# A change to a kernel

A Trainium2 kernel in Tile. Each change is traced through the code before it is run; then its result is given, and at the end why.

## The inputs

From the reference program:

~~~python
D_MODEL = 1024
BATCH = 1
SEQ = 512
DEPTH = 1
CHUNK = 64
Q_BLOCK = 128
N_MEM = 256
EPS = 1e-6
SSD_HEADS = 16
SSD_HEAD_DIM = 64
SSD_D_INNER = SSD_HEADS * SSD_HEAD_DIM
SSD_GROUPS = 4
SSD_STATE = 128
SSD_CONV = 4
SSD_XBC = SSD_D_INNER + 2 * SSD_GROUPS * SSD_STATE
MLA_HEADS = 16
MLA_Q_RANK = 384
MLA_KV_RANK = 256
MLA_NOPE = 64
MLA_ROPE = 32
MLA_V = 64
ROPE_THETA = 10000.0
MIX_WIDTH = SSD_D_INNER + MLA_HEADS * MLA_V
IN_SSD = SSD_D_INNER + SSD_XBC + SSD_HEADS
IN_MLA = MLA_Q_RANK + MLA_KV_RANK + MLA_ROPE
IN_WIDTH = IN_SSD + IN_MLA
MEM_HEADS = 4
MEM_HEAD_DIM = D_MODEL // MEM_HEADS
D_FF = 2816
FFN_CONV = 3
kernel_name = "hybrid_ssd_mla_memory_convffn_block"
~~~

The reference program's inputs, by name, type and shape:

~~~text
x: float32 [1, 512, 1024]
mem: float32 [1, 256, 1024]
positions: int32 [1, 512]
norm_mix_w: float32 [1, 1024]
w_in: float32 [1, 1024, 3760]
ssd_conv_w: float32 [1, 4, 2048]
ssd_conv_b: float32 [1, 2048]
ssd_dt_bias: float32 [1, 16]
ssd_a_log: float32 [1, 16]
ssd_d: float32 [1, 16]
ssd_norm_w: float32 [1, 1024]
mla_q_norm_w: float32 [1, 384]
mla_w_q_up: float32 [1, 384, 1536]
mla_kv_norm_w: float32 [1, 256]
mla_w_kv_up: float32 [1, 256, 2048]
w_out: float32 [1, 2048, 1024]
norm_memx_w: float32 [1, 1024]
norm_mem_w: float32 [1, 1024]
w_mem_q: float32 [1, 1024, 1024]
w_mem_k: float32 [1, 1024, 1024]
w_mem_v: float32 [1, 1024, 1024]
w_mem_o: float32 [1, 1024, 1024]
norm_ffn_w: float32 [1, 1024]
w_ffn_up: float32 [1, 1024, 5632]
ffn_conv_w: float32 [1, 3, 5632]
ffn_conv_b: float32 [1, 5632]
w_ffn_down: float32 [1, 2816, 1024]
norm_final_w: float32 [1024]
~~~

## The kernel

This version passes the check below.

~~~python
from contextlib import ExitStack
import numpy as np
import concourse.bass as bass
import concourse.tile as tile
from concourse import mybir
from concourse._compat import with_exitstack
F32 = mybir.dt.float32
F32R = mybir.dt.float32r
I32 = mybir.dt.int32
AF = mybir.ActivationFunctionType
ALU = mybir.AluOpType
AX = mybir.AxisListType
P = 128
T = 512
NT = T // P
D = 1024
KD = D // P
EPS = 1e-6
SSD_H, SSD_G, SSD_N = 16, 4, 128
HPG = SSD_H // SSD_G
GW = 256
MLA_H, QR, KVR, NOPE, ROPE, VD = 16, 384, 256, 64, 32, 64
QH = NOPE + ROPE
KROWS = QH + NT
C_X, C_B, C_C, C_DT = 1024, 2048, 2560, 3072
LATW = SSD_H + QR + KVR + ROPE
MEM_H, MEM_D, NMEM = 4, 256, 256
FF = 2816
FM = FF // P
MASK_NEG = -float(2 ** 100)
NCONST = 6 * P
def shape_constants():
    t = np.arange(P)[:, None]
    l = np.arange(P)[None, :]
    cen = ((t > 63) & (t <= l)).astype(np.float32) - ((t > l) & (t <= 63))
    c = np.concatenate([t == l, t <= l, cen, t <= l, t > l, np.ones((P, P))], axis=1).astype(np.float32)
    m = np.zeros((NT, 2, T), np.float32)
    for j in range(NT):
        m[j, 0, j * P:j * P + 64] = 1.0
        m[j, 1, j * P + 64:(j + 1) * P] = MASK_NEG
    f = np.array([np.float32(1.0) / np.float32(np.float64(10000.0) ** np.float64(np.float32(i) / np.float32(ROPE)))
                  for i in range(0, ROPE, 2)], np.float32).reshape(1, ROPE // 2)
    return c, m, f
def two_pi_parts():
    rest, parts = 2.0 * np.pi, []
    for _ in range(3):
        e = int(np.floor(np.log2(rest))) - 11
        p = np.floor(rest / 2.0 ** e) * 2.0 ** e
        parts.append(float(p))
        rest -= p
    return parts
@with_exitstack
def tile_block(ctx, tc, x, mem, positions, norm_mix_w, w_in, ssd_conv_w, ssd_conv_b, ssd_dt_bias,
               ssd_a_log, ssd_d, ssd_norm_w, mla_q_norm_w, mla_w_q_up, mla_kv_norm_w, mla_w_kv_up,
               w_out, norm_memx_w, norm_mem_w, w_mem_q, w_mem_k, w_mem_v, w_mem_o, norm_ffn_w,
               w_ffn_up, ffn_conv_w, ffn_conv_b, w_ffn_down, norm_final_w, consts, masks, inv_freq,
               out):
    nc = tc.nc
    PS = bass.MemoryType.PSUM
    base = ctx.enter_context(tc.tile_pool(name="base", bufs=1))
    psum = ctx.enter_context(tc.tile_pool(name="psum", bufs=1, space=PS))
    dram = ctx.enter_context(tc.tile_pool(name="dram", bufs=1, space=bass.MemoryType.DRAM))
    def bank(tag, bufs):
        return psum.tile([P, 512], F32, name=tag, tag=tag, bufs=bufs)
    def acc_bank():
        return bank("acc", 3)
    def tr_bank():
        return bank("tr", 2)
    def s_bank():
        return bank("s", 2)
    def pv_bank():
        return bank("pv", 1)
    def f32(ap):
        return ap.bitcast(F32)
    def split(hi, lo, src, scale=None):
        if scale is None:
            first = nc.scalar.copy(hi, src)
            nc.vector.tensor_tensor(lo, src, f32(hi), ALU.subtract)
            return first.ins
        else:
            nc.scalar.activation(hi, src, AF.Copy, scale=scale)
            nc.vector.scalar_tensor_tensor(lo, src, scale, f32(hi), ALU.mult, ALU.subtract)
    def mm3(acc, lhs, rhs, first, last):
        (lh, ll), (rh, rl) = lhs, rhs
        nc.tensor.matmul(acc, lhsT=lh, rhs=rh, start=first, stop=False)
        nc.tensor.matmul(acc, lhsT=lh, rhs=rl, start=False, stop=False)
        nc.tensor.matmul(acc, lhsT=ll, rhs=rh, start=False, stop=last)
    def tsl(t):
        return slice(t * P, (t + 1) * P)
    cst = base.tile([P, 2 * P], F32, name="cst")
    ident, tril = cst[:, 0:P], cst[:, P:2 * P]
    neg_half = base.tile([P, 1], F32, name="neg_half")
    nc.vector.memset(neg_half, -0.5)
    def transpose(dst, src):
        n = src.shape[0]
        nc.tensor.transpose(dst, src, ident[:n, :n])
    def row_tile(r, src):
        n = r.shape[-1]
        nc.sync.dma_start(r, src.broadcast_to([P, n]))
        return r
    def k4(shape, name, dt=F32):
        return base.tile(list(shape), dt, name=name, tag="k4", bufs=13)
    def k1(shape, name, dt=F32):
        return base.tile(list(shape), dt, name=name, tag="k1", bufs=8)
    def kx(shape, name, dt=F32):
        return base.tile(list(shape), dt, name=name, tag="kx", bufs=1)
    def small(shape, name, bufs=4, dt=F32):
        return base.tile(shape, dt, name=name, tag=name, bufs=bufs)
    def rstd_of(ss, n, tag=""):
        ms = small([P, 1], "ms" + tag, 2 if tag else 4)
        nc.vector.tensor_scalar(ms, ss, 1.0 / n, EPS, ALU.mult, ALU.add)
        rs = small([P, 1], "rs" + tag, 2 if tag else 4)
        nc.gpsimd.tensor_tensor(rs, ms, neg_half, ALU.pow)
        return rs
    def wload(src, a, b):
        raw = base.tile([P, a, b], F32, name="wr", tag="wr", bufs=3)
        nc.sync.dma_start(raw, src)
        return raw
    def wsplit(raw, pool=False):
        _, a, b = raw.shape
        hi = base.tile([P, a, b], F32R, name="wh", tag="wh", bufs=4)
        lo = base.tile([P, a, b], F32R, name="wl", tag="wl", bufs=4)
        if pool:
            nc.scalar.copy(hi, raw)
            nc.vector.tensor_tensor(lo[:, 0:a // 2], raw[:, 0:a // 2], f32(hi[:, 0:a // 2]), ALU.subtract)
            nc.gpsimd.tensor_tensor(lo[:, a // 2:], raw[:, a // 2:], f32(hi[:, a // 2:]), ALU.subtract)
        else:
            split(hi, lo, raw)
        return hi, lo
    def wpage(src, a, b):
        return wsplit(wload(src, a, b))
    def wcols(w, c0, n, k0=0):
        v = w[k0:k0 + D, c0:c0 + n].rearrange("(k p) c -> p k c", p=P)
        if n == P:
            hi, lo = wpage(v, KD, n)
            return [(hi[:, 4 * j:4 * j + 4], lo[:, 4 * j:4 * j + 4]) for j in range(2)]
        return [wpage(v[:, 4 * j:4 * j + 4], 4, n) for j in range(2)]
    def fm_pass(acc, pages, m, act, n0, n1):
        for k in range(KD):
            hi, lo = pages[k // 4]
            mm3(acc[:, n0:n1], (hi[:, k % 4, tsl(m)], lo[:, k % 4, tsl(m)]),
                (act[0][:, k, n0:n1], act[1][:, k, n0:n1]), k == 0, k == KD - 1)
    def gemm_fm(pages, m, act, n, evac):
        acc = acc_bank()[:, :n]
        fm_pass(acc, pages, m, act, 0, n)
        evac(acc)
    def gemm_tm(pages, t, act, n, evac):
        ah, al = act
        acc = acc_bank()[:, :n]
        for k in range(KD):
            hi, lo = pages[k // 4]
            mm3(acc, (ah[:, k, tsl(t)], al[:, k, tsl(t)]), (hi[:, k % 4], lo[:, k % 4]), k == 0, k == KD - 1)
        evac(acc)
    def sq_part(src, ss, junk):
        nc.scalar.activation(junk, src, AF.Square, accum_out=ss)
    def ss_total(parts):
        ss = small([P, 1], "ss")
        nc.vector.tensor_reduce(ss, parts, axis=AX.X, op=ALU.add)
        return ss
    def norm_T(xn, src, wrow, hi, lo, t, ss=None):
        if ss is None:
            ss = small([P, 1], "ss")
            nc.scalar.activation(xn, src, AF.Square, accum_out=ss)
        rs = rstd_of(ss, D)
        for j in range(2):
            h = slice(512 * j, 512 * (j + 1))
            nc.vector.scalar_tensor_tensor(xn[:, h], src[:, h], rs, wrow[:, h], ALU.mult, ALU.mult)
            ps = tr_bank().rearrange("p (k t) -> p k t", k=4)
            for k in range(4):
                transpose(ps[:, k], xn[:, tsl(4 * j + k)])
            split(hi[:, 4 * j:4 * j + 4, tsl(t)], lo[:, 4 * j:4 * j + 4, tsl(t)], ps)
    def act_pair(tag, shape=(P, KD, T)):
        return [base.tile(list(shape), F32R, name=f"{tag}{i}", tag=f"{tag}{i}", bufs=1) for i in "hl"]
    def page(name):
        return base.tile([P, 2, T], F32R, name=name, tag="L", bufs=5)
    hT = act_pair("A")
    fcw = base.tile([P, 3, 2 * FM], F32, name="fcw")
    fcb = base.tile([P, 2 * FM], F32, name="fcb")
    scw = base.tile([P, 4, 16], F32, name="scw")
    scb = base.tile([P, 16], F32, name="scb")
    cosb = base.tile([P, NT, ROPE], F32, name="cosb")
    sinb = base.tile([P, NT, ROPE], F32, name="sinb")
    dt = base.tile([P, NT, SSD_H], F32, name="dt")
    dec = base.tile([P, 3, NT, SSD_H], F32, name="dec")
    cenT = base.tile([P, NT, SSD_H], F32, name="cenT")
    drow = base.tile([P, SSD_H], F32, name="drow")
    acT = dram.tile([NT, SSD_H, P], F32, name="acT")
    memT_d = dram.tile([P, 2, KD, NMEM], F32, name="memT_d")
    x1_d = dram.tile([NT, P, D], F32, name="x1_d")
    H2 = ROPE // 2
    latx = kx([P, 13 * 256], "lat")
    lat = latx[:, 0:NT * LATW].rearrange("p (t c) -> p t c", t=NT)
    def lat_units(c0, n):
        box = {}
        def unit(t):
            if t == 0 and c0:
                box["p"] = wcols(w_in[0], C_DT + c0, n)
            gemm_tm(box["p"], t, hT, n, lambda a: nc.scalar.copy(lat[:, t, c0:c0 + n], a))
        return [lambda t=t: unit(t) for t in range(NT)], box
    if True:
        lat0, lat0_box = lat_units(0, 256)
        nw = k4([1, D], "nw")
        nc.sync.dma_start(nw, norm_mix_w)
        xt = [k4([P, D], "x") for t in range(NT)]
        for h in range(2):
            nc.sync.dma_start(xt[0][:, 512 * h:512 * (h + 1)], x[0, tsl(0), 512 * h:512 * (h + 1)])
        nc.sync.dma_start(ident, consts[:, 0:P])
        raws = [wload(w_in[0][512 * j:512 * (j + 1), C_DT:C_DT + 256].rearrange("(k p) c -> p k c", p=P), 4, 256)
                for j in range(2)]
        for t in range(1, NT):
            nc.sync.dma_start(xt[t], x[0, tsl(t), :])
        nc.sync.dma_start(tril, consts[:, P:2 * P])
        ones = k1([1, P], "ones")
        nc.vector.memset(ones, 1.0)
        wrow = []
        start = tc.manual_schedule(engines={mybir.EngineType.Activation, mybir.EngineType.DVE})
        start.__enter__()
        for h in range(2):
            wrow.append(s_bank())
            nc.tensor.matmul(wrow[h], lhsT=ones, rhs=nw[:, 512 * h:512 * (h + 1)], start=True, stop=True)
        xns = [k4([P, D], "xn") for _ in range(NT)]
        ss0 = k1([P, 2], "ss0")
        for h in range(2):
            nc.scalar.activation(xns[0][:, 512 * h:512 * (h + 1)], xt[0][:, 512 * h:512 * (h + 1)], AF.Square,
                                 accum_out=ss0[:, h:h + 1])
        sst = [ss_total(ss0)]
        rstd = {0: rstd_of(ss_total(ss0), D)}
        ps_ = {}
        def sq(t):
            ss = small([P, 1], "ss")
            nc.scalar.activation(xns[t], xt[t], AF.Square, accum_out=ss)
            rstd[t] = rstd_of(ss, D)
        def tr(t):
            for j in range(2):
                h = slice(512 * j, 512 * (j + 1))
                nc.vector.scalar_tensor_tensor(xns[t][:, h], xt[t][:, h], rstd[t], wrow[j], ALU.mult, ALU.mult)
                ps = ps_[t, j] = tr_bank().rearrange("p (k t) -> p k t", k=4)
                for k in range(4):
                    transpose(ps[:, k], xns[t][:, tsl(4 * j + k)])
        def ev(t):
            for j in range(2):
                last = split(hT[0][:, 4 * j:4 * j + 4, tsl(t)], hT[1][:, 4 * j:4 * j + 4, tsl(t)], ps_[t, j])
            return last
        pages = lat0_box["p"] = []
        tr(0)
        pages.append(wsplit(raws[0], True))
        pages.append(wsplit(raws[1], True))
        ev(0)
        sq(1)
        sq(2)
        tr(1)
        lat0[0]()
        ev(1)
        tr(2)
        sq(3)
        ev(2)
        lat0[1]()
        tr(3)
        last = ev(3)
        lat0[2]()
        lat0[3]()
        start.__exit__(None, None, None)
        dcst = k4([P, 4 * P], "dcst")
        nc.sync.dma_start(dcst, consts[:, 2 * P:])
        nc.sync.dma_start(drow, ssd_d.broadcast_to([P, SSD_H]))
        W = NT * SSD_H
        dtw = k4([P, 16, 64], "dtw")
        bias = row_tile(dtw[:, 0, 0:SSD_H], ssd_dt_bias)
        alog = row_tile(dtw[:, 0, 16:16 + SSD_H], ssd_a_log)
        ea = dtw[:, 0, 32:32 + SSD_H]
        nc.scalar.activation(ea, alog, AF.Exp)
        nc.vector.tensor_scalar(ea, ea, -1.0, None, ALU.mult)
        dt_n = iter(range(1, 16))
        def dt_tile(name):
            return dtw[:, next(dt_n)].rearrange("p (t h) -> p t h", t=NT)
        u = dt_tile("u")
        nc.vector.tensor_tensor(u, lat[:, :, 0:SSD_H], bias.unsqueeze(1).broadcast_to([P, NT, SSD_H]), ALU.add)
        e = dt_tile("e")
        nc.vector.scalar_tensor_tensor(e, u, -1.0, u, ALU.mult, ALU.min)
        nc.scalar.activation(e, e, AF.Exp)
        den = dt_tile("den")
        nc.vector.tensor_scalar(den, e, 2.0, None, ALU.add)
        nc.vector.reciprocal(den, den)
        sv = dt_tile("sv")
        nc.vector.tensor_tensor(sv, e, den, ALU.mult)
        s2 = dt_tile("s2")
        nc.vector.tensor_tensor(s2, sv, sv, ALU.mult)
        ser = dt_tile("ser")
        nc.vector.tensor_scalar(ser, s2, 1.0 / 19, None, ALU.mult)
        for i in range(17, 2, -2):
            nc.vector.scalar_tensor_tensor(ser, ser, 1.0 / i, s2, ALU.add, ALU.mult)
        nc.vector.tensor_tensor(sv, sv, sv, ALU.add)
        nc.vector.scalar_tensor_tensor(ser, ser, 1.0, sv, ALU.add, ALU.mult)
        nc.vector.scalar_tensor_tensor(dt, u, 0.0, ser, ALU.max, ALU.add)
        adt = dt_tile("adt")
        nc.vector.tensor_tensor(adt, dt, ea.unsqueeze(1).broadcast_to([P, NT, SSD_H]), ALU.mult)
        adt2 = adt.rearrange("p t h -> p (t h)")
        cen = dcst[:, 0:P]
        ps = s_bank()
        nc.tensor.matmul(ps[0:W, 0:P], lhsT=adt2, rhs=cen, start=True, stop=True)
        act_ = k1([W, P], "acT_sb")
        nc.vector.tensor_copy(act_, ps[0:W, 0:P])
        nc.sync.dma_start(acT.rearrange("t h l -> (t h) l"), act_)
        ps = s_bank()
        nc.tensor.matmul(ps[:, 0:W], lhsT=cen, rhs=adt2, start=True, stop=True)
        nc.vector.tensor_copy(cenT.rearrange("p t h -> p (t h)"), ps[:, 0:W])
        ps = s_bank()
        for i in range(3):
            nc.tensor.matmul(ps[:, i * W:(i + 1) * W], lhsT=dcst[:, tsl(i + 1)], rhs=adt2, start=True, stop=True)
        nc.scalar.activation(dec.rearrange("p i t h -> p (i t h)"), ps[:, 0:3 * W], AF.Exp)
        cw = k4([16, 5, P], "cw")
        nc.sync.dma_start(cw[:, 0:4], ssd_conv_w[0].rearrange("k (m p) -> m k p", p=P))
        nc.sync.dma_start(cw[:, 4], ssd_conv_b[0].rearrange("(m p) -> m p", p=P))
        ps = tr_bank()
        for k in range(5):
            transpose(ps[:, k * 16:(k + 1) * 16], cw[:, k])
        nc.vector.tensor_scalar(scw.rearrange("p k m -> p (k m)"), ps[:, 0:64], 0.5, None, ALU.mult)
        nc.vector.tensor_scalar(scb, ps[:, 64:80], 0.5, None, ALU.mult)
        fw = k4([2 * FM, 4, P], "fw")
        nc.sync.dma_start(fw[:, 0:3], ffn_conv_w[0].rearrange("k (m p) -> m k p", p=P))
        nc.sync.dma_start(fw[:, 3], ffn_conv_b[0].rearrange("(m p) -> m p", p=P))
        ps = tr_bank()
        psv = ps[:, 0:4 * 2 * FM].rearrange("p (k m) -> p k m", k=4)
        for k in range(4):
            transpose(psv[:, k], fw[:, k])
        nc.vector.tensor_scalar(fcw[:, :, 0:FM], psv[:, 0:3, 0:FM], 0.5, None, ALU.mult)
        nc.vector.tensor_copy(fcw[:, :, FM:], psv[:, 0:3, FM:])
        nc.vector.tensor_scalar(fcb[:, 0:FM], psv[:, 3, 0:FM], 0.5, None, ALU.mult)
        nc.vector.tensor_copy(fcb[:, FM:], psv[:, 3, FM:])
        rot = k4([P, 6, 64], "rot")
        pi_ = rot[:, 5, 0:NT].bitcast(I32)
        nc.sync.dma_start(pi_, positions[0].rearrange("(t p) -> p t", p=P))
        pf = rot[:, 0, 0:NT]
        nc.vector.tensor_copy(pf, pi_)
        fr = row_tile(rot[:, 0, 16:16 + H2], inv_freq)
        ang, kk, klo = (rot[:, i].rearrange("p (t f) -> p t f", t=NT) for i in (1, 2, 3))
        nc.vector.tensor_tensor(ang, pf.unsqueeze(2).broadcast_to([P, NT, H2]),
                                fr.unsqueeze(1).broadcast_to([P, NT, H2]), ALU.mult)
        magic = float(3 * 2 ** 22)
        nc.vector.tensor_scalar(kk, ang, float(1.0 / (2 * np.pi)), magic, ALU.mult, ALU.add)
        nc.vector.tensor_scalar(kk, kk, magic, None, ALU.subtract)
        khi = rot[:, 4].rearrange("p (t f) -> p t f", t=NT).bitcast(F32R)
        split(khi, klo, kk)
        for part in two_pi_parts():
            nc.vector.scalar_tensor_tensor(ang, f32(khi), -part, ang, ALU.mult, ALU.add)
            nc.vector.scalar_tensor_tensor(ang, klo, -part, ang, ALU.mult, ALU.add)
        lim = float(np.float32(3.1415925))
        nc.vector.tensor_scalar(ang, ang, -lim, lim, ALU.max, ALU.min)
        nc.vector.scalar_tensor_tensor(kk, ang, -1.0, ang, ALU.mult, ALU.min)
        nc.vector.tensor_scalar(kk, kk, float(np.pi / 2), None, ALU.add)
        nc.scalar.activation(sinb[:, :, H2:], ang, AF.Sin)
        nc.scalar.activation(cosb[:, :, 0:H2], kk, AF.Sin)
        nc.vector.tensor_copy(cosb[:, :, H2:], cosb[:, :, 0:H2])
        nc.vector.tensor_scalar(sinb[:, :, 0:H2], sinb[:, :, H2:], -1.0, None, ALU.mult)
        mrow = row_tile(k4([P, D], "mrow"), norm_mem_w)
        mT = base.tile([P, 2, KD, NMEM], F32R, name="mT", tag="Bh", bufs=1)
        for s in range(2):
            mr = k4([P, D], "mr")
            nc.sync.dma_start(mr, mem[0, tsl(s), :])
            norm_T(k4([P, D], "xn"), mr, mrow, mT[:, 0], mT[:, 1], s)
        nc.sync.dma_start(memT_d, f32(mT))
    yS = act_pair("B")
    if True:
        def conv_silu(acc, m, i):
            cb_ = cu[i]
            u, th = cb_[:, 0], cb_[:, 1]
            nc.scalar.activation(u, acc, AF.Identity, scale=scw[:, 3, m:m + 1], bias=scb[:, m:m + 1])
            for s in (1, 2, 3):
                nc.vector.scalar_tensor_tensor(u[:, s:], acc[:, :T - s], scw[:, 3 - s, m:m + 1], u[:, s:],
                                               ALU.mult, ALU.add)
            nc.scalar.activation(th, u, AF.Tanh)
            nc.vector.scalar_tensor_tensor(th, th, 1.0, u, ALU.add, ALU.mult)
            return th
        def to_rows(src):
            ps = tr_bank().rearrange("p (t f) -> p t f", t=NT)
            for t in range(NT):
                transpose(ps[:, t], src[:, tsl(t)])
            return ps
        grp = [dict() for _ in range(SSD_G)]
        BC = {"B": [], "C": []}
        cu, Br, xrow, Ms, xss = [], [], [], [], []
        def new(lst, shape, name, dt=F32):
            lst.append(k4(shape, name, dt))
        new(cu, [P, 2, T], "cu")
        BC["B"].append(page("bc"))
        new(Br, [P, 2, NT, P], "Br", F32R)
        new(cu, [P, 2, T], "cu")
        BC["C"].append(page("bc"))
        new(xrow, [P, NT, GW], "xrow")
        BC["B"].append(page("bc"))
        zrow = base.tile([P, NT, GW], F32, name="zrow", tag="L", bufs=5)
        aE = k4([P, 2, HPG, P], "aE")
        gw = [k1([P, GW], "gw")]
        cbms = k1([P, 2, P], "cbm")
        xx = k4([P, 4, HPG, 64], "xdD")
        xd, xDs = xx[:, 0:2], [xx[:, 2], xx[:, 3]]
        new(Ms, [P, 2, HPG, P], "M", F32R)
        new(xss, [P, 2, 2, GW], "xs", F32R)
        new(Ms, [P, 2, HPG, P], "M", F32R)
        new(xss, [P, 2, 2, GW], "xs", F32R)
        Shl = [k1([P, GW], "S", F32R) for _ in range(2)]
        Sraw = small([P, GW], "S", 1)
        y1 = k1([P, HPG, 64], "y1")
        ys = [k1([P, GW], "y") for _ in range(2)]
        new(Br, [P, 2, NT, P], "Br", F32R)
        BC["C"].append(page("bc"))
        new(xrow, [P, NT, GW], "xrow")
        gw.append(k1([P, GW], "gw"))
        xo = [latx[:, NT * LATW + 256 * i:NT * LATW + 256 * (i + 1)] for i in range(2)]
        def bc_unit(g, which):
            st = grp[g]
            def evac(acc):
                v = conv_silu(acc, (8 if which == "B" else 12) + g, which == "C")
                st[which] = BC[which][g % 2]
                split(st[which][:, 0], st[which][:, 1], v)
                st["v"] = v
            gemm_fm(wcols(w_in[0], (C_B if which == "B" else C_C) + P * g, P), 0, hT, T, evac)
        def bc_rows(g, which):
            st = grp[g]
            if which == "B":
                st["Br"] = Br[g % 2]
                split(st["Br"][:, 0], st["Br"][:, 1], to_rows(st["v"]))
        def x_unit(g, j):
            st = grp[g]
            if j == 0:
                st["x"] = xrow[g % 2]
                st["xp"] = wcols(w_in[0], C_X + GW * g, GW)
            def evac(acc):
                st["v"] = conv_silu(acc, 2 * g + j, j)
            gemm_fm(st["xp"], j, hT, T, evac)
        def x_rows(g, j):
            nc.scalar.copy(grp[g]["x"][:, :, tsl(j)], to_rows(grp[g]["v"]))
        def z_unit(g, t):
            st = grp[g]
            if t == 0:
                st["z"] = zrow
                st["zp"] = wcols(w_in[0], GW * g, GW)
                st["gw"] = row_tile(gw[g % 2], ssd_norm_w[:, g * GW:(g + 1) * GW])
            def evac(acc):
                zt = st["z"][:, t]
                nc.scalar.activation(zt, acc, AF.Tanh, scale=0.5)
                nc.vector.scalar_tensor_tensor(zt, zt, 1.0, acc, ALU.add, ALU.mult)
            gemm_tm(st["zp"], t, hT, GW, evac)
        def xbc_units(g):
            return [(lambda w=w: bc_unit(g, w), lambda w=w: bc_rows(g, w)) for w in "BC"] + \
                   [(lambda j=j: x_unit(g, j), lambda j=j: x_rows(g, j)) for j in range(2)]
        def bch(a, n=64):
            return a.unsqueeze(2).broadcast_to([P, HPG, n])
        def h3(a):
            return a.rearrange("p (h d) -> p h d", h=HPG)
        def ssd_a(g, c):
            st, hs = grp[g], slice(g * HPG, (g + 1) * HPG)
            B, C = st["B"], st["C"]
            b = (g * NT + c) % 2
            E = aE[:, b]
            nc.gpsimd.dma_start(E, acT[c, hs, :].unsqueeze(0).broadcast_to([P, HPG, P]))
            cb = s_bank()[:, 0:P]
            mm3(cb, (B[:, 0, tsl(c)], B[:, 1, tsl(c)]), (C[:, 0, tsl(c)], C[:, 1, tsl(c)]), True, True)
            cbm = cbms[:, b]
            nc.vector.tensor_tensor(cbm, cb, tril, ALU.mult)
            for h in range(HPG):
                hh = g * HPG + h
                nc.scalar.activation(E[:, h], E[:, h], AF.Relu, scale=-1.0, bias=cenT[:, c, hh:hh + 1])
            nc.scalar.activation(E, E, AF.Exp, scale=-1.0)
            nc.vector.tensor_tensor(E, E, cbm.unsqueeze(1).broadcast_to([P, HPG, P]), ALU.mult)
            M = Ms[b]
            split(M[:, 0], M[:, 1], E)
            xr = h3(st["x"][:, c])
            nc.gpsimd.tensor_tensor(xd[:, 0], xr, bch(dt[:, c, hs]), ALU.mult)
            nc.gpsimd.tensor_tensor(xd[:, 1], xd[:, 0], bch(dec[:, 1, c, hs]), ALU.mult)
            xs = xss[b]
            split(xs[:, 0], xs[:, 1], xd.rearrange("p i h d -> p i (h d)"))
            xD = xDs[b]
            nc.gpsimd.tensor_tensor(xD, xr, bch(drow[:, hs]), ALU.mult)
            st[c] = (M, xs, xD)
        def ssd_b(g, c):
            st, hs = grp[g], slice(g * HPG, (g + 1) * HPG)
            C, Br = st["C"], st["Br"]
            M, xs, xD = st[c]
            if c:
                yo = s_bank()[:, 0:GW]
                S = st["S"][1]
                mm3(yo, (C[:, 0, tsl(c)], C[:, 1, tsl(c)]), S, True, True)
                nc.vector.tensor_tensor(y1, h3(yo), bch(dec[:, 0, c, hs]), ALU.mult)
                nc.gpsimd.tensor_tensor(xD, xD, y1, ALU.add)
            if c < NT - 1:
                sn = s_bank()[:, 0:GW]
                mm3(sn, (Br[:, 0, c], Br[:, 1, c]), (xs[:, 0, 1], xs[:, 1, 1]), True, True)
                if c == 0:
                    raw = Sraw
                    nc.scalar.copy(raw, sn)
                else:
                    raw = st["S"][0]
                    nc.gpsimd.tensor_tensor(h3(raw), h3(raw), bch(dec[:, 2, c, hs]), ALU.mult)
                    nc.vector.tensor_tensor(raw, sn, raw, ALU.add)
                split(Shl[0], Shl[1], raw)
                st["S"] = (raw, Shl)
            yd = h3(pv_bank()[:, 0:GW])
            for h in range(HPG):
                d = slice(h * 64, (h + 1) * 64)
                mm3(yd[:, h], (M[:, 0, h], M[:, 1, h]), (xs[:, 0, 0, d], xs[:, 1, 0, d]), True, True)
            y = ys[(g * NT + c) % 2]
            nc.vector.tensor_tensor(h3(y), yd, xD, ALU.add)
            nc.vector.scalar_tensor_tensor(y, y, 0.5, st["z"][:, c], ALU.mult, ALU.mult)
            ss = small([P, 1], "ssy", 2)
            sq_part(y, ss, xD.rearrange("p h d -> p (h d)"))
            rs = rstd_of(ss, GW, "y")
            nc.vector.scalar_tensor_tensor(y, y, rs, st["gw"], ALU.mult, ALU.mult)
            st["y", c] = y
        def ssd_d(g, c):
            y = grp[g].pop(("y", c))
            ps = tr_bank()[:, 0:GW].rearrange("p (k t) -> p k t", k=2)
            for k in range(2):
                transpose(ps[:, k], y[:, tsl(k)])
            split(yS[0][:, 2 * g:2 * g + 2, tsl(c)], yS[1][:, 2 * g:2 * g + 2, tsl(c)], ps)
        LT = []
        def lat_norm(t):
            if t == 0:
                LT.extend(k4([P, 2, T], "lt", F32R) for _ in range(3))
                LT.extend(page("lt") for _ in range(2))
                qkl = k4([P, 1024], "qkl")
                box["qw"], box["kvw"] = row_tile(qkl[:, 0:QR], mla_q_norm_w), row_tile(qkl[:, QR:QR + KVR], mla_kv_norm_w)
                box["ln"] = qkl[:, QR + KVR:]
                nc.vector.tensor_scalar(box["qw"], box["qw"], float(QH) ** -0.5, None, ALU.mult)
                x4 = k4([P, 4, 256], "xo")
                xo.extend(x4[:, i] for i in range(4))
            if True:
                for o, n, w, l0, l1, ln in ((0, QR, box["qw"], 0, 3, box["ln"]), (QR, KVR, box["kvw"], 3, 5, gw[0])):
                    ss = small([P, 1], "ssl", 2)
                    src = lat[:, t, SSD_H + o:SSD_H + o + n]
                    nc.scalar.activation(ln, src, AF.Square, accum_out=ss)
                    rs = rstd_of(ss, n, "l")
                    nc.vector.scalar_tensor_tensor(ln, src, rs, w, ALU.mult, ALU.mult)
                    ps = tr_bank().rearrange("p (k t) -> p k t", k=4)
                    for k in range(l0, l1):
                        transpose(ps[:, k - l0], ln[:, tsl(k - l0)])
                    for k in range(l0, l1):
                        split(LT[k][:, 0, tsl(t)], LT[k][:, 1, tsl(t)], ps[:, k - l0])
                kr = lat[:, t, SSD_H + QR + KVR:]
                tmp = small([P, ROPE], "krt", 1)
                nc.vector.tensor_tensor(tmp[:, 0:H2], kr[:, H2:], sinb[:, t, 0:H2], ALU.mult)
                nc.vector.tensor_tensor(tmp[:, H2:], kr[:, 0:H2], sinb[:, t, H2:], ALU.mult)
                nc.vector.tensor_tensor(kr, kr, cosb[:, t], ALU.mult)
                nc.vector.tensor_tensor(kr, kr, tmp, ALU.add)
        with tc.issue_after(last):
            for u, rows in xbc_units(0):
                u()
                rows()
        box = {}
        def out_part(half, i):
            j, t = divmod(i, NT)
            cc = slice(256 * j, 256 * (j + 1))
            if t == 0:
                v = w_out[0][512 * half:512 * (half + 1), cc].rearrange("(k p) c -> p k c", p=P)
                box["p"] = wpage(v, 4, 256)
            hi, lo = box["p"]
            xs_ = (xo1 if half else xo)[i % (4 if half else 6)]
            nc.sync.dma_start(xs_, x1_d[t, :, cc] if half else x[0, tsl(t), cc])
            acc = acc_bank()[:, 0:256]
            for k in range(4):
                kk = 4 * half + k
                mm3(acc, (yS[0][:, kk, tsl(t)], yS[1][:, kk, tsl(t)]), (hi[:, k], lo[:, k]), k == 0, k == 3)
            nc.vector.tensor_tensor(xs_, acc, xs_, ALU.add)
            nc.sync.dma_start(x1_d[t, :, cc], xs_)
        seq = [(g, c) for g in range(SSD_G) for c in range(NT)]
        late = lat_units(256, 256)[0] + lat_units(512, LATW - 512)[0]
        parts = [lambda i=i: out_part(0, i) for i in range(16)]
        ssd_a(0, 0)
    yM = act_pair("A")
    if True:
        qrow = [k4([P, 2, 4, QH], "qrow") for _ in range(2)]
        kts, qts = [], []
        def setup_kq():
            for b in range(2):
                kt = k4([P, 2, T], f"kt{b}", F32R)
                qt = k4([P, 2, T], f"qt{b}", F32R)
                for i, (tl, w) in enumerate(((qt, masks[:, 0]), (kt, masks[:, 1]))):
                    nc.vector.memset(f32(tl[QH:KROWS, 1]), 0.0)
                    nc.gpsimd.dma_start(tl[QH:KROWS, 0], w)
                kts.append(kt)
                qts.append(qt)
            ps = tr_bank()
            for t in range(NT):
                transpose(ps[0:QH, tsl(t)], lat[:, t, LATW - QH:])
            for kt in kts:
                split(kt[NOPE:QH, 0], kt[NOPE:QH, 1], ps[NOPE:QH])
        st = {}
        rts = [k1([P, 4, ROPE], "rt") for _ in range(2)]
        wkh, wkl = (page(n).rearrange("p i (n c) -> p i n c", n=2) for n in ("wkh", "wkl"))
        vs = [k4([P, 2, 2, 4, VD], "v", F32R) for _ in range(2)]
        pbs = [k4([P, 1024], "p") for _ in range(2)]
        p1s = [k1([P, 2 * P], "p1") for _ in range(2)]
        xo1 = [k1([P, 256], "xs_") for _ in range(4)]
        PT = kx([P, 2, 13, P], "PT", F32R)
        yt = base.tile([P, T], F32, name="yt", tag="L", bufs=5)
        def q_up(q4):
            wq = mla_w_q_up[0][:, q4 * 4 * QH:(q4 + 1) * 4 * QH].rearrange("(k p) c -> p k c", p=P)
            pa = wpage(wq[:, 0:2], 2, 4 * QH)
            pb = wpage(wq[:, 2:3], 1, 4 * QH)
            st["q"] = []
            for t in range(NT):
                acc = acc_bank()[:, 0:4 * QH]
                for k in range(3):
                    hi, lo = (pa[0][:, k], pa[1][:, k]) if k < 2 else (pb[0][:, 0], pb[1][:, 0])
                    mm3(acc, (LT[k][:, 0, tsl(t)], LT[k][:, 1, tsl(t)]), (hi, lo), k == 0, k == 2)
                r = qrow[t // 2][:, t % 2]
                nc.scalar.copy(r.rearrange("p h c -> p (h c)"), acc)
                tm = rts[t % 2]
                bc = lambda a: a.unsqueeze(1).broadcast_to([P, 4, a.shape[1]])
                nc.gpsimd.tensor_tensor(tm[:, :, 0:H2], r[:, :, NOPE + H2:], bc(sinb[:, t, 0:H2]), ALU.mult)
                nc.gpsimd.tensor_tensor(tm[:, :, H2:], r[:, :, NOPE:NOPE + H2], bc(sinb[:, t, H2:]), ALU.mult)
                nc.gpsimd.tensor_tensor(r[:, :, NOPE:], r[:, :, NOPE:], bc(cosb[:, t]), ALU.mult)
                nc.gpsimd.tensor_tensor(r[:, :, NOPE:], r[:, :, NOPE:], tm, ALU.add)
                st["q"].append(r)
        def kv_page(q4):
            wkv = mla_w_kv_up[0][:, q4 * 512:(q4 + 1) * 512].rearrange("(k p) c -> p k c", p=P)
            raw = base.tile([P, 2, 512], F32, name="wr", tag="wr", bufs=3)
            nc.sync.dma_start(raw, wkv)
            for k in range(2):
                pv4 = lambda tl: tl[:, k].rearrange("p n (h d) -> p h n d", h=4)
                split(pv4(wkh), pv4(wkl), raw[:, k].rearrange("p (h n d) -> p h n d", h=4, n=2))
        def v_up():
            kh, kl = wkh, wkl
            st["v"] = []
            for t in range(NT):
                acc = acc_bank()[:, 0:256]
                for k in range(2):
                    mm3(acc, (LT[3 + k][:, 0, tsl(t)], LT[3 + k][:, 1, tsl(t)]), (kh[:, k, 1], kl[:, k, 1]),
                        k == 0, k == 1)
                v = vs[t // 2][:, t % 2]
                a4 = acc.rearrange("p (r e d) -> p r e d", r=2, e=2)
                nc.scalar.copy(v[:, :, 0::3], a4)
                nc.vector.tensor_tensor(v[:, :, 1:3], a4, f32(v[:, :, 0::3]), ALU.subtract)
                st["v"].append(v)
        def k_pair(pr):
            kh, kl = wkh, wkl
            acc = acc_bank()
            for k in range(2):
                mm3(acc, (kh[:, k, 0, tsl(pr)], kl[:, k, 0, tsl(pr)]), (LT[3 + k][:, 0], LT[3 + k][:, 1]), k == 0, k == 1)
            for e in range(2):
                split(kts[e][0:NOPE, 0], kts[e][0:NOPE, 1], acc[e * NOPE:(e + 1) * NOPE])
        def prep(h):
            if h % 4 == 0:
                kv_page(h // 4)
            if h % 2 == 0:
                k_pair(h % 4 // 2)
            ps = tr_bank()
            for t in range(NT):
                transpose(ps[0:QH, tsl(t)], st["q"][t][:, h % 4])
            split(qts[h % 2][0:QH, 0], qts[h % 2][0:QH, 1], ps[0:QH])
        POFF = (384, None, 0, 512)
        def scores(h, qi):
            q, k = qts[h % 2], kts[h % 2]
            n = P * (qi + 1)
            s = s_bank()[:, 0:n]
            mm3(s, (q[0:KROWS, 0, tsl(qi)], q[0:KROWS, 1, tsl(qi)]), (k[0:KROWS, 0, 0:n], k[0:KROWS, 1, 0:n]), True, True)
            nm = small([P, 1], "nm")
            nc.vector.tensor_reduce(nm, s, axis=AX.X, op=ALU.max, negate=True)
            p_ = p1s[h % 2] if qi == 1 else pbs[h % 2][:, POFF[qi]:POFF[qi] + n]
            rsum = small([P, 1], "rsum")
            nc.scalar.activation(p_, s, AF.Exp, bias=nm, accum_out=rsum)
            ri = small([P, 1], "ri")
            nc.vector.reciprocal(ri, rsum)
            nc.gpsimd.tensor_scalar(p_, p_, ri, 1.0, ALU.mult, ALU.mult)
            st["p", h, qi] = p_
        def probs_T(h, qi):
            p_ = st.pop(("p", h, qi))
            ps = tr_bank()[:, 0:P * (qi + 1)].rearrange("p (k t) -> p k t", t=P)
            for k in range(qi + 1):
                transpose(ps[:, k], p_[:, tsl(k)])
            split(PT[:, 0, qi:4 * qi + 1:3], PT[:, 1, qi:4 * qi + 1:3], ps)
        def pv(h):
            h4, e = h % 4, h % 2
            acc = pv_bank()
            for kt in range(NT):
                lhs = st["v"][kt][:, h4 // 2, 2 * e:2 * e + 2].rearrange("p e d -> p (e d)")
                for i in range(2):
                    nc.tensor.matmul(acc[:, kt * P:], lhsT=lhs, rhs=PT[:, i, 4 * kt:3 * kt + NT],
                                     start=(kt == 0 and i == 0), stop=(kt == NT - 1 and i == 1))
            y = yt
            main, other = (slice(0, VD), slice(VD, P)) if e == 0 else (slice(VD, P), slice(0, VD))
            nc.scalar.copy(y[main], acc[other])
            nc.vector.tensor_tensor(y[main], acc[main], y[main], ALU.add)
            if e == 1:
                split(yM[0][:, h // 2], yM[1][:, h // 2], y)
        mem = {}
        def mem_k(m):
            if m == 0:
                mem["T"] = base.tile([P, 2, KD, NMEM], F32R, name="memT", tag="Bh", bufs=1)
                mem["K"] = base.tile([P, 2, KD, NMEM], F32R, name="memk", tag="Bl", bufs=1)
                for i in range(2):
                    nc.gpsimd.dma_start(mem["T"][:, i], memT_d[:, i])
            if m % 2 == 0:
                mem["p"] = wcols(w_mem_k[0], P * m, 256)
            mk_, mT_ = mem["K"], mem["T"]
            gemm_fm(mem["p"], m % 2, (mT_[:, 0], mT_[:, 1]), NMEM, lambda a: split(mk_[:, 0, m], mk_[:, 1, m], a))
        def part(n):
            for _ in range(n):
                parts.pop(0)()
        for i, (g, c) in enumerate(seq):
            if g + 1 < SSD_G:
                if c == 0:
                    fills = xbc_units(g + 1)
                fills[c][0]()
            z_unit(g, c)
            if g + 1 < SSD_G:
                fills[c][1]()
            elif c < 2:
                for u in late[4 * c:4 * c + 4]:
                    u()
            if i:
                ssd_d(*seq[i - 1])
            if i + 1 < len(seq):
                ssd_a(*seq[i + 1])
            else:
                setup_kq()
                q_up(0)
            if g + 1 == SSD_G and c:
                lat_norm(2 * c - 2) if c < 3 else None
                part(2)
                lat_norm(2 * c - 1) if c < 3 else None
            ssd_b(g, c)
            if g + 1 == SSD_G and c:
                part(2)
        prep(0)
        ssd_d(*seq[-1])
        mv_ = []
        def mem_v(i):
            j, s = divmod(i, 2)
            mact = (mem["T"][:, 0], mem["T"][:, 1])
            if s == 0:
                mem["p"] = wcols(w_mem_v[0], 256 * j, 256)
                mv_.append(page("memv").rearrange("p i (s d) -> p i s d", s=2))
            mv = mv_[j]
            gemm_tm(mem["p"], s, mact, 256, lambda a: split(mv[:, 0, s], mv[:, 1, s], a))
        v_units = [lambda i=i: mem_v(i) for i in range(8)]
        fills = parts + [lambda i=i: out_part(1, i) for i in range(16)] + [lambda m=m: mem_k(m) for m in range(8)]
        fills += v_units[:4]
        def FILL(i, qi):
            return int(i < 0) or int(qi == 1 or (qi == 2 and i > 6))
        for i in range(-1, MLA_H):
            if i >= 0 and i % 4 == 0:
                v_up()
            for qi in range(NT):
                if i + 1 < MLA_H:
                    scores(i + 1, qi)
                if qi == 3 and i + 2 < MLA_H:
                    prep(i + 2)
                if i >= 0:
                    probs_T(i, qi)
                for _ in range(FILL(i, qi)):
                    if fills:
                        fills.pop(0)()
            if i >= 0:
                pv(i)
            if i % 4 == 1 and i + 3 < MLA_H:
                q_up((i + 3) // 4)
        for u in fills:
            u()
    class Pages:
        def __init__(self, tiles, i):
            self.tiles, self.i = tiles, i
        def __getitem__(self, ix):
            p, k, n = ix
            return self.tiles[k][p, self.i, n]
    mk_, mT = mem["K"], mem["T"]
    mact = (mT[:, 0], mT[:, 1])
    xt = []
    for t in range(NT):
        xx = k4([P, D], "x")
        nc.sync.dma_start(xx, x1_d[t])
        xt.append(xx)
    def residual(w, k0, act):
        ssp = small([P, NT, 4], "ssp", 2)
        def unit(j, t, pages):
            def evac(acc):
                xs_ = xt[t][:, 256 * j:256 * (j + 1)]
                nc.vector.tensor_tensor(xs_, acc, xs_, ALU.add)
                sq_part(xs_, ssp[:, t, j:j + 1], acc)
            gemm_tm(pages, t, act, 256, evac)
        for j in range(4):
            pages = wcols(w, 256 * j, 256, k0)
            if j < 3:
                for t in range(NT):
                    unit(j, t, pages)
        return ssp, lambda t: unit(3, t, pages)
    ssp, last_unit = residual(w_out[0], D, yM)
    for t in range(NT):
        last_unit(t)
    if True:
        wrow = row_tile(k4([P, D], "wrow"), norm_memx_w)
        h2 = act_pair("A")
        xn2 = kx([P, 3, D], "xn2")
        for i, u in enumerate(v_units[4:]):
            u()
            t = i - 0
            if 0 <= t < NT:
                norm_T(xn2[:, t % 3], xt[t], wrow, h2[0], h2[1], t, ss_total(ssp[:, t]))
        qbuf = base.tile([P, 2, 2, 2, T], F32R, name="mq", tag="Bh", bufs=1)
        oM = [k4([P, 2, T], "oM", F32R) for _ in range(KD)]
        qs = {}
        def mq(hd, m):
            if m == 0:
                qs["p"] = wcols(w_mem_q[0], MEM_D * hd, MEM_D)
            q = qbuf[:, hd % 2, m]
            gemm_fm(qs["p"], m, h2, T, lambda a: split(q[:, 0], q[:, 1], a, float(MEM_D) ** -0.5))
            qs[hd, m] = q
        def msc(hd, t):
            s = s_bank()[:, 0:NMEM]
            for m in range(2):
                q = qs[hd, m]
                mm3(s, (q[:, 0, tsl(t)], q[:, 1, tsl(t)]), (mk_[:, 0, 2 * hd + m], mk_[:, 1, 2 * hd + m]), m == 0, m == 1)
            nm = small([P, 1], "nm")
            nc.vector.tensor_reduce(nm, s, axis=AX.X, op=ALU.max, negate=True)
            p_ = probs[:, t]
            rsum = small([P, 1], "rsum")
            nc.scalar.activation(p_, s, AF.Exp, bias=nm, accum_out=rsum)
            ri = small([P, 1], "ri")
            nc.vector.reciprocal(ri, rsum)
            nc.gpsimd.tensor_scalar(p_, p_, ri, 1.0, ALU.mult, ALU.mult)
            qs["s", t] = p_
        def mpt(PT, t):
            ps = tr_bank()[:, 0:NMEM].rearrange("p (k t) -> p k t", t=P)
            for k in range(2):
                transpose(ps[:, k], qs["s", t][:, tsl(k)])
            split(PT[:, 0, :, tsl(t)], PT[:, 1, :, tsl(t)], ps)
        probs = k4([P, NT, NMEM], "mp")
        for m in range(2):
            mq(0, m)
        PT = kx([P, 2, 2, T], "mPT", F32R)
        for hd in range(MEM_H):
            for t in range(NT):
                msc(hd, t)
            if hd + 1 < MEM_H:
                mq(hd + 1, 0)
            for t in range(NT):
                mpt(PT, t)
            if hd + 1 < MEM_H:
                mq(hd + 1, 1)
            for m in range(2):
                acc = pv_bank()
                for s in range(2):
                    mm3(acc, (mv_[hd][:, 0, s, tsl(m)], mv_[hd][:, 1, s, tsl(m)]), (PT[:, 0, s], PT[:, 1, s]), s == 0, s == 1)
                split(oM[2 * hd + m][:, 0], oM[2 * hd + m][:, 1], acc)
        ssp, last_unit = residual(w_mem_o[0], 0, (Pages(oM, 0), Pages(oM, 1)))
    if True:
        h3t = act_pair("A")
        wrow = row_tile(k4([P, D], "wrow"), norm_ffn_w)
        xn3 = kx([P, 3, D], "xn3")
        E_ = mybir.EngineType
        with tc.manual_schedule(engines={E_.PE, E_.Activation, E_.DVE}):
            pg0 = wcols(w_ffn_up[0], 0, 256)
            accs0 = []
            rs3, ps3 = {}, {}
            def sums(t):
                rs3[t] = rstd_of(ss_total(ssp[:, t]), D)
            def scaled(t):
                for j in range(2):
                    h = slice(512 * j, 512 * (j + 1))
                    nc.vector.scalar_tensor_tensor(xn3[:, t % 3, h], xt[t][:, h], rs3[t], wrow[:, h], ALU.mult, ALU.mult)
            def turn(t):
                for j in range(2):
                    ps = ps3[t, j] = (s_bank() if t % 2 else tr_bank()).rearrange("p (k t) -> p k t", k=4)
                    for k in range(4):
                        transpose(ps[:, k], xn3[:, t % 3, tsl(4 * j + k)])
            def store(t):
                for j in range(2):
                    split(h3t[0][:, 4 * j:4 * j + 4, tsl(t)], h3t[1][:, 4 * j:4 * j + 4, tsl(t)], ps3[t, j])
            last_unit(0)
            sums(0)
            scaled(0)
            last_unit(1)
            sums(1)
            scaled(1)
            last_unit(2)
            sums(2)
            turn(0)
            turn(1)
            store(0)
            scaled(2)
            store(1)
            last_unit(3)
            sums(3)
            turn(2)
            accs0 += [acc_bank() for _ in range(2)]
            store(2)
            for n0 in (0, 256):
                for m in range(2):
                    fm_pass(accs0[m], pg0, m, h3t, n0, n0 + 256)
                if n0 == 0:
                    scaled(3)
                    turn(3)
                    store(3)
        acts = []
        for tag in ("Bh", "Bl"):
            tl = base.tile([P, 4, 2, T], F32R, name="actB", tag=tag, bufs=1)
            acts += [tl[:, i] for i in range(4)]
        acts += [page("act") for _ in range(5)]
        acts += [k4([P, 2, T], "act", F32R) for _ in range(9)]
        cbuf = kx([P, 6, T], "cbuf")
        rot_ = {}
        def ctile(name):
            i = rot_[name] = 1 - rot_.get(name, 1)
            return cbuf[:, ("ug", "uv", "th").index(name) * 2 + i]
        def conv(acc, m, name):
            u = ctile(name)
            nc.scalar.activation(u, acc, AF.Identity, scale=fcw[:, 2, m:m + 1], bias=fcb[:, m:m + 1])
            for s in (1, 2):
                nc.vector.scalar_tensor_tensor(u[:, s:], acc[:, :T - s], fcw[:, 2 - s, m:m + 1], u[:, s:],
                                               ALU.mult, ALU.add)
            return u
        def gate(g):
            th = ctile("th")
            nc.scalar.activation(th, g, AF.Tanh)
            nc.vector.scalar_tensor_tensor(th, th, 1.0, g, ALU.add, ALU.mult)
            return th
        for j in range(FM // 2):
            pg = wcols(w_ffn_up[0], 256 * j, 256) if j else pg0
            ths = []
            for m in range(2):
                if j == 0:
                    ths.append(gate(conv(accs0[m], m, "ug")))
                else:
                    gemm_fm(pg, m, h3t, T, lambda a: ths.append(gate(conv(a, 2 * j + m, "ug"))))
            pv_ = wcols(w_ffn_up[0], FF + 256 * j, 256)
            for m in range(2):
                mi = 2 * j + m
                def evac(a):
                    th = ths[m]
                    nc.vector.tensor_tensor(th, th, conv(a, FM + mi, "uv"), ALU.mult)
                    split(acts[mi][:, 0], acts[mi][:, 1], th)
                gemm_fm(pv_, m, h3t, T, evac)
        fin = kx([P, 3, T], "fin")
        frow = row_tile(fin[:, 0:2].rearrange("p a n -> p (a n)"), norm_final_w)
        ssf = small([P, NT, 3], "ssf", 1)
        def down(nh, ts_, staggered=False):
            full, halves = (slice(0, 512),), (slice(0, 256), slice(256, 512))
            cols = {t: halves if staggered and t == ts_[-1] else full for t in ts_}
            accs = {}
            for t in ts_:
                for c in cols[t]:
                    accs[t, c.start] = (acc_bank() if len(accs) < 3 else s_bank())[:, 0:c.stop - c.start]
            held = []
            def add(t, kp, page, c):
                hi, lo = page
                for k in range(2):
                    kt = 2 * kp + k
                    mm3(accs[t, c.start], (acts[kt][:, 0, tsl(t)], acts[kt][:, 1, tsl(t)]), (hi[:, k, c], lo[:, k, c]),
                        kt == 0, kt == FM - 1)
            for kp in range(FM // 2):
                v = w_ffn_down[0][kp * 2 * P:(kp + 1) * 2 * P, nh * 512:(nh + 1) * 512].rearrange("(k p) c -> p k c", p=P)
                page = wpage(v, 2, 512)
                if staggered and kp >= FM // 2 - 3:
                    held.append((kp, page))
                else:
                    for t in ts_:
                        for c in cols[t]:
                            add(t, kp, page, c)
            for t in ts_:
                for i, c in enumerate(cols[t]):
                    for kp, page in held:
                        add(t, kp, page, c)
                    xs_ = xt[t][:, nh * 512 + c.start:nh * 512 + c.stop]
                    nc.vector.tensor_tensor(xs_, accs[t, c.start], xs_, ALU.add)
                    sq_part(xs_, ssf[:, t, nh + i:nh + i + 1], fin[:, 2, c])
                if nh:
                    finish(t, 1 + len(cols[t]))
        def finish(t, n):
            rs = rstd_of(ss_total(ssf[:, t, 0:n]), D)
            a, b = xt[t][:, 0:512], xt[t][:, 512:]
            nc.vector.scalar_tensor_tensor(b, b, rs, frow[:, 512:], ALU.mult, ALU.mult)
            nc.sync.dma_start(out[0, tsl(t), 512:], b)
            nc.scalar.activation(a, a, AF.Copy, scale=rs)
            nc.sync.dma_start(out[0, tsl(t), 0:512], a)
        down(0, range(NT))
        for t in range(NT):
            nc.vector.tensor_tensor(xt[t][:, 0:512], xt[t][:, 0:512], frow[:, 0:512], ALU.mult)
        down(1, (0, 1))
        down(1, (2, 3), staggered=True)
_INS = ['x', 'mem', 'positions', 'norm_mix_w', 'w_in', 'ssd_conv_w', 'ssd_conv_b', 'ssd_dt_bias',
        'ssd_a_log', 'ssd_d', 'ssd_norm_w', 'mla_q_norm_w', 'mla_w_q_up', 'mla_kv_norm_w',
        'mla_w_kv_up', 'w_out', 'norm_memx_w', 'norm_mem_w', 'w_mem_q', 'w_mem_k', 'w_mem_v',
        'w_mem_o', 'norm_ffn_w', 'w_ffn_up', 'ffn_conv_w', 'ffn_conv_b', 'w_ffn_down', 'norm_final_w']
def kernel(**inputs):
    import concourse.bacc as _bacc
    from concourse.bass_utils import run_bass_kernel_spmd as _run
    nc = _bacc.Bacc("TRN2", target_bir_lowering=False, num_devices=1)
    arrays, args = {}, []
    named = [(n, np.ascontiguousarray(inputs[n])) for n in _INS]
    named[-1] = ('norm_final_w', named[-1][1].reshape(1, D))
    named += list(zip(('consts', 'masks', 'inv_freq'), shape_constants()))
    for name, a in named:
        arrays[f"in_{name}_dram"] = a
        args.append(nc.dram_tensor(f"in_{name}_dram", a.shape, mybir.dt.from_np(a.dtype), kind="ExternalInput").ap())
    args.append(nc.dram_tensor("out_0_dram", (1, T, D), F32, kind="ExternalOutput").ap())
    with tile.TileContext(nc, schedule_with_timeline_sim=True) as tc:
        tile_block(tc, *args)
    r = _run(nc, [arrays], core_ids=[0])
    return r.results[0]["out_0_dram"]
~~~

## The check

Each version is built for the chip and then run in the instruction-level simulator with its race detector on. The run must end, and the outputs must be finite and agree with the reference within bounds. A version can fail by a data race, a semaphore race, a deadlock, NaN or inf, wrong values, a read of memory that it has not written, or a refusal by the build. The simulator fills memory that was never written with NaN and refuses most reads of bytes that still belong to an earlier tile. Tile gives a tile its slot at its first write; tiles of one tag take their slots in the order in which the code first writes them, while other ready work may be reordered; a deadlock over slots is found when the kernel is built. The race detector takes semaphore waits and drains, with what follows from them, as order. Queue order serves between TensorE's matmuls and transposes, except in the row-tile case below; on another engine it does not order a compute instruction's write after an earlier compute instruction's read, whatever the distance. It also counts as data races, when nothing orders them, two engines on one PSUM bank and 32-partition quadrant, reads included; two matmuls from different row tiles of one tiling mode into one bank and quadrant; and two Pool instructions in which different Q7 cores both read or both write the same 16 partitions, the cores being counted from each operand's start partition. A wait on an engine's compute instruction covers its earlier compute instructions. Most reads of SBUF or PSUM bytes last written under another tensor's name are refused, padding included.

## Change 1, to the kernel above

~~~diff
--- before.py
+++ after.py
@@ -144,9 +144,9 @@
         acc = acc_bank()[:, :n]
         fm_pass(acc, pages, m, act, 0, n)
         evac(acc)
-    def gemm_tm(pages, t, act, n, evac):
+    def gemm_tm(pages, t, act, n, evac, new=acc_bank):
         ah, al = act
-        acc = acc_bank()[:, :n]
+        acc = new()[:, :n]
         for k in range(KD):
             hi, lo = pages[k // 4]
             mm3(acc, (ah[:, k, tsl(t)], al[:, k, tsl(t)]), (hi[:, k % 4], lo[:, k % 4]), k == 0, k == KD - 1)
@@ -777,7 +777,7 @@
                 xs_ = xt[t][:, 256 * j:256 * (j + 1)]
                 nc.vector.tensor_tensor(xs_, acc, xs_, ALU.add)
                 sq_part(xs_, ssp[:, t, j:j + 1], acc)
-            gemm_tm(pages, t, act, 256, evac)
+            gemm_tm(pages, t, act, 256, evac, s_bank if 4 * j + t in (3,4) else acc_bank)
         for j in range(4):
             pages = wcols(w, 256 * j, 256, k0)
             if j < 3:
@@ -791,11 +791,12 @@
         wrow = row_tile(k4([P, D], "wrow"), norm_memx_w)
         h2 = act_pair("A")
         xn2 = kx([P, 3, D], "xn2")
-        for i, u in enumerate(v_units[4:]):
-            u()
-            t = i - 0
-            if 0 <= t < NT:
-                norm_T(xn2[:, t % 3], xt[t], wrow, h2[0], h2[1], t, ss_total(ssp[:, t]))
+        left = v_units[4:]
+        for step in (0,1,None,2,None,3,None,None):
+            if step is None:
+                left.pop(0)()
+            else:
+                norm_T(xn2[:, step % 3], xt[step], wrow, h2[0], h2[1], step, ss_total(ssp[:, step]))
         qbuf = base.tile([P, 2, 2, 2, T], F32R, name="mq", tag="Bh", bufs=1)
         oM = [k4([P, 2, T], "oM", F32R) for _ in range(KD)]
         qs = {}
~~~

### Trace

1. The diff, hunk by hunk.
 - Hunk 1: `gemm_tm` gains `new=acc_bank`, and `acc = new()[:, :n]` replaces `acc_bank()[:, :n]`. It touches PSUM tags "acc" (3 bufs) and possibly "s" (2 bufs).
 - Hunk 2: inside `residual`, the call passes `s_bank if 4 * j + t in (3,4) else acc_bank`. It moves units (j=0,t=3) and (j=1,t=0) to tag "s", in both uses of `residual`.
 - Hunk 3: the loop that alternated `u()` and `norm_T` becomes the list `(0,1,None,2,None,3,None,None)`. It touches xn2 (tag "kx"), h2 (tags "Al"/"Ah"), tags "tr", "ss", "ms", "rs", and the v units' "acc", "wr", "wh", "wl", "L".

2. Names in hunk 1. The default `acc_bank` is evaluated at the `def` of `gemm_tm`; `def acc_bank()` and `def s_bank()` stand above it. Is there a clash with the later `def new(lst, shape, name, dt=F32)`? That one is a local of `tile_block`; inside `gemm_tm` the parameter shadows it, and the later function is called only with `cu`, `Br` and the like. Callers `unit` in `lat_units`, `z_unit` and `mem_v` pass five positional arguments, so they get "acc" as before. Closed.

3. Arithmetic of hunk 2. `in` binds looser than `+`, so the test is `(4*j+t) in (3,4)`. The trips: j=0: t=0,1,2 give 0,1,2 → acc; t=3 gives 3 → s. j=1: t=0 gives 4 → s; t=1..3 give 5..7 → acc. j=2 gives 8..11 → acc. `last_unit(t)` calls `unit(3, t, pages)`, 12..15 → acc. So two "s" tiles per residual, against 2 bufs.

4. Shape and legality of the new bank. `s_bank()` is `psum.tile([P, 512], F32...)`, one 2 KiB bank; `[:, :256]` is the same view as in "acc". The matmul group is 24 matmuls, first with `start` true for k=0. The Trainium skill's PSUM page says the first matmul clears the written-bits over its whole bank and quadrants; does another group live in that bank? The tile owns the whole bank alone, so no other partial sum can be lost. The evac then does `nc.vector.tensor_tensor(xs_, acc, xs_, ALU.add)`, with one PSUM input and a SBUF one, followed by `sq_part(xs_, ssp[...], acc)`, which has ScalarE write 256 fp32 junk into the same bank after VectorE's read. That is an fp32 write to PSUM by ScalarE, legal, and Tile orders the pair by the shared tile. The PSUM total stays 3+2+2+1 = 8 banks.

5. Slots of tag "s" around the first residual. Earlier "s" tiles are from `scores(h, qi)`, the last being `scores(15, 3)`. Their readers are the `tensor_reduce` and the Exp activation. Both come in the code before `residual(w_out[0], D, yM)`. Does that Exp depend on anything after the residual? It writes `pbs[1]`, whose earlier readers are `probs_T(13, ...)`; nothing later. So the release of both slots does not depend on units 3 and 4. The next "s" tiles are `msc(0, t)`; they wait on units 3 and 4, whose last access is `sq_part`. Those need only yM pages, `wr`/`wh`/`wl` pages and xt, all earlier in code. No cycle.

6. Slots of "s" around the second residual, `residual(w_mem_o[0], 0, ...)`. Predecessors are `msc(3, 2)` and `msc(3, 3)`, read by their reduce and Exp. Units 3 and 4 need oM, written by the evacuations of the pv bank, which need `mpt` and so the probabilities. The Exp that frees the "s" slot comes before those. Successors: `turn(1)` and `turn(3)` inside `manual_schedule`, two banks each through `s_bank() if t % 2 else tr_bank()`. `turn(1)` is after `last_unit(2)` in the PE order, while units 3 and 4 are before the block altogether. Could a fixed engine order trap them? Units j<3 are traced before the block, and `last_unit(0)` reads `ssp`-adjacent columns only, so units 3 and 4 need nothing from the block. The manual part uses "acc" for units 12..15, then `accs0 += [acc_bank() for _ in range(2)]`; that order is untouched. Closed.

7. The list in hunk 3. `step is None` distinguishes 0 from None, so norm 0 is not skipped. Order: n0, n1, v4, n2, v5, n3, v6, v7. There are four Nones and `v_units[4:]` has four entries, so `left` ends empty and `pop` never underruns. All four rows t=0..3 of h2 are written.

8. Do n0 and n1 read anything the v units produced? `norm_T(xn2[:, step % 3], xt[step], wrow, h2[0], h2[1], step, ss_total(ssp[:, step]))`: `ssp[:, t]` has its four columns written by units j=0..2 and `last_unit(t)`, all before. The `xt` columns are likewise final. `wrow` is loaded by `row_tile` just before the loop. `ident` is from the start. With `ss` given, the Square branch is skipped, and xn's halves are written before the transposes read them. Every byte has a writer.

9. h2 takes tags "Ah"/"Al" from yM. The first h2 write now precedes v4. yM's last readers are the matmuls of `last_unit(3)`, ahead in code. xn2 takes "kx" from PT, whose last reader is `pv(15)`. Neither release depends on v4..v7, so norm first creates no cycle. xn2 slot 0 is reused by n3: its earlier readers are n0's transposes, which Tile tracks on the one tile. PE runs these before n3's with "tr" cycling in code order: two per norm, 2 bufs.

10. v units. `mem_v(4)`: `divmod` gives j=2, s=0, loads `mem["p"]`, appends to `mv_` (length 2 → 3, since v0..v3 ran in `fills`). `mem_v(5)` reuses `mem["p"]`; between them stands n2, which takes no wh/wl page and does not set `mem["p"]`. v6 appends index 3, v7 uses it. `mem["T"]` in tag "Bh" must outlive v7: `qbuf` with tag "Bh" is first written by `mq(0, 0)`, after the loop. Relative order in "L", "wr", "wh", "wl", "acc" is the same as before.

11. Tag "k4": x4 tiles + wrow = 5; then `probs` is first written in `msc(0, 0)`, and oM (8) later. 4 + 1 + 8 = 13 once wrow is released by n3, which is before `msc`. n3 is now ahead of v6 and v7, so the release does not move behind a k4 claimant. Small tags "ss", "ms", "rs" have 4 bufs, one per norm, each read within its norm. Closed.

12. Leaked loop names: the old loop set `i`, `u`, `t`. Later uses bind their own (`for t in range(NT)`, function parameters); `mem_v` lambdas bind `i=i`. Nothing reads a leaked value.

13. Pool work: only `rstd_of`'s `pow` on [P,1] tiles starting at partition 0, so each Q7 core stays on its own partitions. The Pool neighbours n0 and n1 write different `rs` slots.

14. Weighing. No fault was found. The riskiest new access is the residual's group in an "s" bank with ScalarE's junk write into it. It is closed by the bank being a whole tile whose former readers (`nc.scalar.activation(p_, s, AF.Exp, ...)`) come earlier in code and whose next claimants come later. The values are the same sums in the same order. The forecast is a pass.

Verdict before the run: it passes the check (chance of passing: 95 in 100).

### Result

The version passed the check.

## Why change 1 passed

A near version read memory that it had not written, or went out of bounds:

~~~text
RuntimeError: Attempt to read data for sbuf tensor Ah_6339 (id: 602) accessed memory that's potentially conflicting with
  - Ah_677 (line 173, id: 109)
~~~

From that version to this one:

~~~diff
--- before.py
+++ after.py
@@ -145,7 +145,7 @@
         fm_pass(acc, pages, m, act, 0, n)
         evac(acc)
-    def gemm_tm(pages, t, act, n, evac):
+    def gemm_tm(pages, t, act, n, evac, new=acc_bank):
         ah, al = act
-        acc = acc_bank()[:, :n]
+        acc = new()[:, :n]
         for k in range(KD):
             hi, lo = pages[k // 4]
@@ -778,5 +778,5 @@
                 nc.vector.tensor_tensor(xs_, acc, xs_, ALU.add)
                 sq_part(xs_, ssp[:, t, j:j + 1], acc)
-            gemm_tm(pages, t, act, 256, evac)
+            gemm_tm(pages, t, act, 256, evac, s_bank if 4 * j + t in (3,4) else acc_bank)
         for j in range(4):
             pages = wcols(w, 256 * j, 256, k0)
@@ -792,9 +792,10 @@
         h2 = act_pair("A")
         xn2 = kx([P, 3, D], "xn2")
-        for i, u in enumerate(v_units[4:]):
-            u()
-            t = i - 1
-            if 0 <= t < NT:
-                norm_T(xn2[:, t % 3], xt[t], wrow, h2[0], h2[1], t, ss_total(ssp[:, t]))
+        left = v_units[4:]
+        for step in (0,1,None,2,None,3,None,None):
+            if step is None:
+                left.pop(0)()
+            else:
+                norm_T(xn2[:, step % 3], xt[step], wrow, h2[0], h2[1], step, ss_total(ssp[:, step]))
         qbuf = base.tile([P, 2, 2, 2, T], F32R, name="mq", tag="Bh", bufs=1)
         oM = [k4([P, 2, T], "oM", F32R) for _ in range(KD)]
~~~

The easiest place to break was coverage of `h2`. `mq` passes all of `h2` to `gemm_fm(qs["p"], m, h2, T, ...)`, so 512 token columns in 8 k-slices are read, and `norm_T` is the only writer, 128 columns per call.

The line that keeps this right is `for step in (0,1,None,2,None,3,None,None)`. It names 0, 1, 2 and 3 once each, tests `step is None` so that 0 is not skipped, and its four Nones empty `v_units[4:]`, which holds units 4 to 7.

The near version used `t = i - 1` over the same four units. Its `t` runs -1, 0, 1, 2, so `norm_T` for row tile 3 never ran and columns 384 to 511 of `h2` were unwritten. `h2` shares the single slot of its tags with earlier activations. The message, a read of `Ah_6339` conflicting with `Ah_677`, fits that: most likely the first `mq` matmul to read `h2[0]`, though the message names no instruction. The rule that refuses bytes of an earlier tile comes from the check.

The two "s" units per residual are safe because each takes a whole bank, its former score readers stand earlier in the code, and the later claimants come after.

On a chip. No chip run of this version is shown, and a pass in the simulator leaves that open.

The trace in hindsight. The forecast was right. Step 7 decided it, by counting that "All four rows t=0..3 of h2 are written"; step 8 added that every byte that `norm_T` itself reads has a writer. The count of step 7 is the fact the near version lacked; what step 8 states held there too.

Step 6 is false in "reads `ssp`-adjacent columns only": `last_unit(0)` is `unit(3, 0, pages)`, which reads `pages`, the `oM` tiles and `xt[0]` columns 768 to 1023, and writes those `xt` columns and `ssp[:, 0, 3:4]`. Its conclusion stands, since units 3 and 4 are traced before the block.

The pass settles the slot doubts of steps 5, 6, 9 and 11 for the build.

To carry over. When a loop that interleaves two kinds of work is rewritten as a shifted index or an explicit list, enumerate the indices each kind really receives and compare them with the range the later consumer reads.
